# A change to a kernel

A Trainium2 kernel in Tile. Each change is traced through the code before it is run; then its result is given, and at the end why.

## The inputs

From the reference program:

~~~python
D_MODEL = 2048
BATCH = 1
SEQ = 512
DEPTH = 1
CONV_WIDTH = 3
CONV_GROUPS = 8
D_CONV = D_MODEL // 2
HGRN_HEADS = 8
HGRN_DK = 128
HGRN_DV = (D_MODEL // 2) // HGRN_HEADS
D_HGRN_K = HGRN_HEADS * HGRN_DK
D_HGRN_V = HGRN_HEADS * HGRN_DV
CHUNK = 64
D_FF = ((8 * D_MODEL // 3 + 255) // 256) * 256
N_MOD = 6
EPS = 1e-6
SPLITS = (D_CONV, D_CONV, D_CONV, D_HGRN_K, D_HGRN_K, D_HGRN_V, D_HGRN_V, D_MODEL, D_MODEL)
D_IN = sum(SPLITS)
kernel_name = "hybrid_conv_hgrn2_gated_merge_block"
_drawn_inputs = setup_inputs
def setup_inputs(seed: int = 0) -> dict:
    key = jax.random.key(seed)
    ks = jax.random.split(key, 20)
    def nrm(k, shape, fan_in):
        return jax.random.normal(k, shape, jnp.float32) * (fan_in ** -0.5)
    def gain(k, shape):
        return 1.0 + 0.02 * jax.random.normal(k, shape, jnp.float32)
    return {
        "x": jax.random.normal(ks[0], (BATCH, SEQ, D_MODEL), jnp.float32),
        "c": jax.random.normal(ks[1], (BATCH, D_MODEL), jnp.float32),
        "w_ada": nrm(ks[2], (DEPTH, D_MODEL, N_MOD * D_MODEL), D_MODEL) * 0.5,
        "b_ada": 0.02 * jax.random.normal(ks[3], (DEPTH, N_MOD * D_MODEL), jnp.float32),
        "norm_mix_g": gain(ks[4], (DEPTH, D_MODEL)),
        "w_in": nrm(ks[5], (DEPTH, D_MODEL, D_IN), D_MODEL),
        "conv_w": nrm(ks[6], (DEPTH, CONV_WIDTH, D_CONV), CONV_WIDTH),
        "lb_param": jax.random.normal(ks[7], (DEPTH + 1, D_HGRN_K), jnp.float32),
        "gnorm_g": gain(ks[8], (DEPTH, HGRN_DV)),
        "w_conv_out": nrm(ks[9], (DEPTH, D_CONV, D_MODEL), D_CONV),
        "w_hgrn_out": nrm(ks[10], (DEPTH, D_HGRN_V, D_MODEL), D_HGRN_V),
        "w_o": nrm(ks[11], (DEPTH, D_MODEL, D_MODEL), D_MODEL),
        "norm_ffn_g": gain(ks[12], (DEPTH, D_MODEL)),
        "w_ffn_gate": nrm(ks[13], (DEPTH, D_MODEL, D_FF), D_MODEL),
        "w_ffn_up": nrm(ks[14], (DEPTH, D_MODEL, D_FF), D_MODEL),
        "w_ffn_down": nrm(ks[15], (DEPTH, D_FF, D_MODEL), D_FF),
        "norm_final_g": gain(ks[16], (D_MODEL,)),
    }
def setup_inputs(seed=0):
    import zlib
    import numpy as np
    out = dict(_drawn_inputs(seed))
    spreads = {}
    factors = {'norm_mix_g': 7.437,
     'lb_param': 21.726,
     'gnorm_g': 200.0,
     'norm_ffn_g': 64.0,
     'norm_final_g': 24.111}
    for name, (base, spread) in spreads.items():
        noise = np.random.default_rng([zlib.crc32(name.encode()), seed]).standard_normal(out[name].shape)
        drawn = base * np.exp(spread * noise) if base else spread * noise
        out[name] = __import__('jax').numpy.asarray(drawn.astype(out[name].dtype))
    for name, factor in factors.items():
        out[name] = (out[name] * factor).astype(out[name].dtype)
    return out
~~~

## The kernel

This version passes the check below.

~~~python
from contextlib import ExitStack
import concourse.bass as bass
import concourse.tile as tile
from concourse import mybir
from concourse._compat import with_exitstack
F32 = mybir.dt.float32
F32R = mybir.dt.float32r
U32 = mybir.dt.uint32
AF = mybir.ActivationFunctionType
ALU = mybir.AluOpType
P = 128
T = 512
D = 2048
KC = 16
EPS = 1e-6
LEVELS = (32, 16, 8, 4, 2, 1)
NLV = len(LEVELS) + 1
LOOK = 2
COL_C = 0
COL_B = 16
COL_GM = 112
COL_GF = 128
COL_GL = 144
COL_GN = 160
COL_LB = 161
COL_CW = 177
NCOL = 201
GUARD_T = 2.0 ** -32
GUARD_A = 2.0 ** 64 - 2.0 ** 40
GUARD_C = -64.0 * 0.6931471805599453 / GUARD_A
@with_exitstack
def hybrid_block_kernel(ctx: ExitStack, tc: tile.TileContext, xt, cols, wam, war, win, wco, who, wo, wg, wu, wd,
                        cf, out):
    nc = tc.nc
    cp = ctx.enter_context(tc.tile_pool(name="const", bufs=1))
    ap_ = ctx.enter_context(tc.tile_pool(name="act", bufs=37))
    wp = ctx.enter_context(tc.tile_pool(name="wts", bufs=3))
    mm_ps = ctx.enter_context(tc.tile_pool(name="mmps", bufs=3, space=bass.MemoryType.PSUM))
    ax_ps = ctx.enter_context(tc.tile_pool(name="axps", bufs=2, space=bass.MemoryType.PSUM))
    cnt = [0]
    def nm(s):
        cnt[0] += 1
        return f"{s}{cnt[0]}"
    def act(dt=F32, shape=(P, 2, T)):
        return ap_.tile(list(shape), dt, tag="act", name=nm("a"))
    def aux(shape=(P, T)):
        return ax_ps.tile(list(shape), F32, tag="aux", name=nm("x"))
    def mmt(shape=(P, 2, T)):
        return mm_ps.tile(list(shape), F32, tag="mm", name=nm("m"))
    V, S, G, TE = nc.vector, nc.scalar, nc.gpsimd, nc.tensor
    cfs = cp.tile([P, 768 + 64 * NLV], F32, name="cfs")
    col = cp.tile([P, NCOL], F32, name="col")
    nc.sync.dma_start(col, cols)
    nc.sync.dma_start(cfs, cf)
    ident = cfs[:, 0:128]
    ones = cfs[:, 128:256]
    rmask = cfs[:, 256:768]
    cms = cfs[:, 768:768 + 64 * NLV].bitcast(U32).rearrange("p (l j) -> p l j", j=64)
    csil = cp.tile([P, KC], F32, name="csil")
    modc = cp.tile([P, 96], F32, name="modc")
    lbc = cp.tile([P, 64], F32, name="lbc")
    smat = cp.tile([P, 2, 4, P], F32, name="smat")
    rowt = cp.tile([P, T], F32, name="rowt")
    epsc = cp.tile([P, 1], F32, name="epsc")
    G.memset(epsc, EPS)
    G.memset(smat, 0.0)
    def flat(t):
        return t.rearrange("p a b -> p (a b)")
    wlist = []
    wstate = {"dma": 0, "prep": 0, "use": 0, "raw": {}, "hl": {}}
    def w_dma():
        i = wstate["dma"]
        if i >= len(wlist):
            return
        raw = wp.tile([P, 1024], F32, tag="raw", name=nm("wr"))
        nc.sync.dma_start(raw, wlist[i])
        wstate["raw"][i] = raw
        wstate["dma"] = i + 1
    def w_prep():
        i = wstate["prep"]
        if i >= len(wlist):
            return
        while wstate["dma"] <= i:
            w_dma()
        raw = wstate["raw"].pop(i)
        hi = wp.tile([P, 4, 256], F32R, tag="hi", name=nm("wh"))
        lo = wp.tile([P, 4, 256], F32R, tag="lo", name=nm("wl"))
        S.copy(flat(hi), raw)
        V.tensor_tensor(flat(lo), raw, flat(hi).bitcast(F32), op=ALU.subtract)
        wstate["hl"][i] = (hi, lo)
        wstate["prep"] = i + 1
    def next_w(look=LOOK):
        i = wstate["use"]
        while wstate["prep"] <= min(i + look, len(wlist) - 1):
            w_prep()
        while wstate["dma"] <= min(i + look + 1, len(wlist) - 1):
            w_dma()
        wstate["use"] = i + 1
        return wstate["hl"].pop(i)
    background = []
    def bg(n=1):
        for _ in range(n):
            while background:
                try:
                    next(background[0])
                    break
                except StopIteration:
                    background.pop(0)
    def drain():
        while background:
            bg()
    def split(src, eng=None):
        hi, lo = act(F32R), act(F32R)
        S.copy(flat(hi), flat(src))
        V.tensor_tensor(flat(lo), flat(src), flat(hi).bitcast(F32), op=ALU.subtract)
        return hi, lo
    def kslice(pairs, kc):
        hi, lo = pairs[kc // 2]
        return hi[:, kc % 2, :], lo[:, kc % 2, :]
    def mm3(ps, w, kc, n, a, first, last):
        hi, lo = w
        ah, al = a
        wh = hi[:, kc, n * P:(n + 1) * P]
        wl = lo[:, kc, n * P:(n + 1) * P]
        TE.matmul(ps, wh, ah, start=first, stop=False)
        TE.matmul(ps, wh, al, start=False, stop=False)
        TE.matmul(ps, wl, ah, start=False, stop=last)
    def proj(pairs, nkq, k0=0, nbg=1):
        ps = mmt()
        for kq in range(nkq):
            w = next_w()
            for kc in range(4):
                a = kslice(pairs, k0 + kq * 4 + kc)
                for n in range(2):
                    mm3(ps[:, n, :], w, kc, n, a, kq == 0 and kc == 0, kq == nkq - 1 and kc == 3)
            bg(nbg)
        return ps
    def rstd(ps, n):
        t = act()
        V_in = t[:, 0, :]
        S.activation(V_in, ps, AF.Sqrt, bias=epsc, scale=1.0 / n)
        V.reciprocal(t[:, 1, :], V_in)
        return t[:, 1, :]
    def bc2(a):
        return a.unsqueeze(1).to_broadcast([P, 2, T])
    def winblk(j):
        return [win[j, kq] for kq in range(4)]
    for kq in range(4):
        for j in (12, 16, 24):
            wlist.append(win[j, kq])
    for hp in range(4):
        if hp:
            wlist.extend(winblk(12 + hp) + winblk(16 + hp) + winblk(24 + hp))
        wlist.extend(winblk(20 + hp))
    for j in range(8):
        wlist.extend(winblk(36 + j))
    for j in range(8):
        wlist.extend([who[j, kq] for kq in range(2)])
    for j in range(4):
        wlist.extend(winblk(4 + j) + winblk(8 + j) + winblk(j))
    for j in range(8):
        wlist.extend(winblk(28 + j) + [wco[j, kq] for kq in range(2)])
    for j in range(8):
        wlist.extend([wo[j, kq] for kq in range(4)])
    FG = (3, 3, 2, 2, 1)
    g0 = 0
    for g in FG:
        for hpair in range(2 * g0, 2 * (g0 + g)):
            wlist.extend([wg[hpair, kq] for kq in range(4)])
            wlist.extend([wu[hpair, kq] for kq in range(4)])
        for j in range(8):
            wlist.extend([wd[j, kq] for kq in range(g0, g0 + g)])
        g0 += g
    S.activation(csil, col[:, COL_C:COL_C + KC], AF.Silu)
    c32 = act()
    c32v = flat(c32)[:, 0:KC * 32].rearrange("p (k m) -> p k m", m=32)
    V.tensor_copy(c32v, csil.unsqueeze(2).to_broadcast([P, KC, 32]))
    xn = []
    ms = aux()
    for j in range(8):
        xp = act()
        nc.sync.dma_start(xp, xt[j])
        sq = act()
        S.activation(flat(sq), flat(xp), AF.Square)
        for n in range(2):
            TE.matmul(ms, ones, sq[:, n, :], start=(j == 0 and n == 0), stop=(j == 7 and n == 1))
        xn.append(xp)
    rs = rstd(ms, D)
    for j in range(8):
        V.tensor_tensor(xn[j], xn[j], bc2(rs), op=ALU.mult)
    h = []
    pq, pf, pg = mmt(), mmt(), mmt()
    wq = None
    for n in range(KC):
        aps = aux()
        for kq in range(4):
            wt = act()
            nc.sync.dma_start(flat(wt), wam[n, kq])
            wv = flat(wt).rearrange("p (k n) -> p k n", k=4)
            for k in range(4):
                TE.matmul(aps[32 * k:32 * k + 32, 0:256], c32v[:, kq * 4 + k, :], wv[:, k, :],
                          start=(kq == 0), stop=(kq == 3), skip_group_check=True)
        arow = act()
        ar = flat(arow)[:, 0:256]
        S.copy(ar, aps[:, 0:256])
        tps = aux()
        for i in range(2):
            TE.transpose(tps[:, i * P:(i + 1) * P], ar[:, i * P:(i + 1) * P], ident)
        scol = cp.tile([P, 6], F32, name=nm("scol"), tag="scol", bufs=3)
        V.tensor_reduce(scol[:, 0:2], tps[:, 0:256].rearrange("p (i q r) -> p i q r", q=4, r=32)[:, :, :, 0],
                        axis=mybir.AxisListType.X, op=ALU.add)
        V.tensor_scalar(scol[:, 2:3], scol[:, 0:1], col[:, COL_B + 16 + n:COL_B + 17 + n], 1.0, op0=ALU.add, op1=ALU.add)
        V.tensor_tensor(scol[:, 3:4], scol[:, 2:3], col[:, COL_GM + n:COL_GM + n + 1], op=ALU.mult)
        V.tensor_tensor(scol[:, 4:5], scol[:, 1:2], col[:, COL_B + n:COL_B + n + 1], op=ALU.add)
        j, e = n // 2, n % 2
        if e == 0:
            hh, hl = act(F32R), act(F32R)
            h.append((hh, hl))
        V.tensor_scalar(xn[j][:, e, :], xn[j][:, e, :], scol[:, 3:4], scol[:, 4:5], op0=ALU.mult, op1=ALU.add)
        S.copy(hh[:, e, :], xn[j][:, e, :])
        V.tensor_tensor(hl[:, e, :], xn[j][:, e, :], hh[:, e, :].bitcast(F32), op=ALU.subtract)
        if n % 4 == 0:
            wq = [next_w(0) for _ in range(3)]
        for w, ps in zip(wq, (pq, pf, pg)):
            for m in range(2):
                mm3(ps[:, m, :], w, n % 4, m, kslice(h, n), n == 0, n == KC - 1)
    lt = lbc[:, 0:8]
    V.tensor_tensor(lt, col[:, COL_LB:COL_LB + 8], col[:, COL_LB + 8:COL_LB + 16], op=ALU.max)
    V.tensor_tensor(lbc[:, 8:16], col[:, COL_LB:COL_LB + 8], lt, op=ALU.subtract)
    V.tensor_tensor(lbc[:, 16:24], col[:, COL_LB + 8:COL_LB + 16], lt, op=ALU.subtract)
    S.activation(lbc[:, 8:24], lbc[:, 8:24], AF.Exp)
    V.tensor_tensor(lbc[:, 24:32], lbc[:, 8:16], lbc[:, 16:24], op=ALU.add)
    V.reciprocal(lbc[:, 32:40], lbc[:, 24:32])
    lbv = lbc[:, 40:48]
    olb = lbc[:, 48:56]
    V.tensor_tensor(lbv, lbc[:, 8:16], lbc[:, 32:40], op=ALU.mult)
    V.tensor_scalar(olb, lbv, -1.0, 1.0, op0=ALU.mult, op1=ALU.add)
    def vproj():
        ps = mmt((P, 4, 256))
        for kq in range(4):
            hi, lo = next_w()
            for kc in range(4):
                ah, al = kslice(h, kq * 4 + kc)
                f, l = kq == 0 and kc == 0, kq == 3 and kc == 3
                for t in range(4):
                    ts_ = slice(t * P, (t + 1) * P)
                    TE.matmul(ps[:, t, :], ah[:, ts_], hi[:, kc, :], start=f and t % 2 == 0, stop=False, skip_group_check=True)
                    TE.matmul(ps[:, t, :], al[:, ts_], hi[:, kc, :], start=False, stop=False, skip_group_check=True)
                    TE.matmul(ps[:, t, :], ah[:, ts_], lo[:, kc, :], start=False, stop=l, skip_group_check=True)
            bg()
        return ps
    def evac_qfg(hp, pq, pf, pg):
        E = act()
        S.activation(flat(E), flat(pf), AF.Exp, scale=-1.0)
        q = act()
        S.activation(flat(q), flat(pq), AF.Silu)
        sg = act()
        S.activation(flat(sg), flat(pg), AF.Silu)
        return q, E, sg
    def evac_v(ps):
        v = act(F32, (P, 4, 256))
        S.copy(flat(v), flat(ps))
        return v
    o_t = []
    def core(hp, q, E, sg, v):
        V.tensor_scalar(flat(E), flat(E), 2.0 ** 120, 1.0, op0=ALU.min, op1=ALU.add)
        yield
        f = act()
        for e in range(2):
            V.reciprocal(f[:, e, :], E[:, e, :])
            yield
        for e in range(2):
            hd = 2 * hp + e
            V.tensor_scalar(f[:, e, :], f[:, e, :], olb[:, hd:hd + 1], lbv[:, hd:hd + 1], op0=ALU.mult, op1=ALU.add)
        a = act()
        V.tensor_scalar(flat(a), flat(f), GUARD_T, GUARD_A, op0=ALU.is_lt, op1=ALU.mult)
        lf = act()
        V.scalar_tensor_tensor(flat(lf), flat(a), 1.0, flat(f), op0=ALU.add, op1=ALU.mult)
        S.activation(flat(lf), flat(lf), AF.Ln)
        V.scalar_tensor_tensor(flat(lf), flat(a), GUARD_C, flat(lf), op0=ALU.mult, op1=ALU.add)
        k = f
        V.tensor_scalar(flat(k), flat(f), -1.0, 1.0, op0=ALU.mult, op1=ALU.add)
        yield
        L = act()
        for e in range(2):
            V.tensor_tensor_scan(L[:, e, :], rmask, lf[:, e, :], 0.0, op0=ALU.mult, op1=ALU.add)
        yield
        for li in range(0, NLV, 2):
            xs = []
            for lv in range(li, min(li + 2, NLV)):
                if lv == NLV - 1:
                    xs.append((k, q))
                    continue
                m = LEVELS[lv]
                nb = 1024 // (2 * m)
                X = act()
                Lv = flat(L).rearrange("p (b j) -> p b j", j=2 * m)
                Xv = flat(X).rearrange("p (b j) -> p b j", j=2 * m)
                kv = flat(k).rearrange("p (b j) -> p b j", j=2 * m)
                qv = flat(q).rearrange("p (b j) -> p b j", j=2 * m)
                ref = Lv[:, :, m - 1:m].to_broadcast([P, nb, m])
                V.tensor_tensor(Xv[:, :, 0:m], ref, Lv[:, :, 0:m], op=ALU.subtract)
                V.tensor_tensor(Xv[:, :, m:2 * m], Lv[:, :, m:2 * m], ref, op=ALU.subtract)
                S.activation(flat(X), flat(X), AF.Exp)
                V.tensor_tensor(Xv[:, :, 0:m], Xv[:, :, 0:m], kv[:, :, 0:m], op=ALU.mult)
                V.tensor_tensor(Xv[:, :, m:2 * m], Xv[:, :, m:2 * m], qv[:, :, m:2 * m], op=ALU.mult)
                xs.append((X, X))
                yield
            for e in range(2):
                sp = aux((P, 2, 4, 64))
                for i, (xa, xb) in enumerate(xs):
                    for c in range(8):
                        pr = 64 * (c % 2)
                        tt = slice(c * 64, c * 64 + 64)
                        TE.matmul(sp[pr:pr + 64, i, c // 2, :], xa[:, e, tt], xb[:, e, tt], start=True, stop=True,
                                  skip_group_check=True)
                for i in range(len(xs)):
                    for pr in (0, 64):
                        V.copy_predicated(smat[pr:pr + 64, e, :, pr:pr + 64],
                                          cms[pr:pr + 64, li + i, :].unsqueeze(1).to_broadcast([64, 4, 64]),
                                          sp[pr:pr + 64, i, :, :])
                yield
        EA = act()
        S.activation(flat(EA), flat(L), AF.Exp)
        EB = act()
        Lc = flat(L).rearrange("p (c j) -> p c j", j=64)
        EBc = flat(EB).rearrange("p (c j) -> p c j", j=64)
        V.tensor_tensor(EBc, Lc[:, :, 63:64].to_broadcast([P, 16, 64]), Lc, op=ALU.subtract)
        S.activation(flat(EB), flat(EB), AF.Exp)
        gl = cp.tile([P, 24], F32, name=nm("gl"), tag="gl", bufs=2)
        EAc = flat(EA).rearrange("p (c j) -> p c j", j=64)
        EAd = flat(EA).rearrange("p (c z j) -> p c z j", z=2, j=64)
        V.tensor_copy(gl[:, 0:16], EAc[:, :, 63])
        glv = gl[:, 0:16].rearrange("p (c z) -> p c z", z=2)
        V.tensor_tensor(gl[:, 16:24], glv[:, :, 0], glv[:, :, 1], op=ALU.mult)
        V.tensor_tensor(flat(EA), flat(EA), flat(q), op=ALU.mult)
        V.tensor_tensor(flat(EB), flat(EB), flat(k), op=ALU.mult)
        yield
        for e in range(2):
            sp = aux((P, 4, 64))
            for c in range(4):
                TE.matmul(sp[0:64, c, :], EB[:, e, c * 128:c * 128 + 64], EA[:, e, c * 128 + 64:c * 128 + 128],
                          start=True, stop=True, skip_group_check=True)
            S.copy(smat[0:64, e, :, 64:128], sp[0:64, :, :])
        yield
        EBd = flat(EB).rearrange("p (c z j) -> p c z j", z=2, j=64)
        V.tensor_tensor(EAd[:, :, 1, :], EAd[:, :, 1, :], glv[:, :, 0:1].to_broadcast([P, 8, 64]), op=ALU.mult)
        V.tensor_tensor(EBd[:, :, 0, :], EBd[:, :, 0, :], glv[:, :, 1:2].to_broadcast([P, 8, 64]), op=ALU.mult)
        yield
        kT = act(F32, (P, 2, 3, P))
        st = act(F32, (P, 2, 3, P))
        for e in range(2):
            tp = aux((P, 3, P))
            for c in range(3):
                TE.transpose(tp[:, c, :], EB[:, e, c * P:(c + 1) * P], ident)
            S.copy(kT[:, e, :, :], tp)
        yield
        for e in range(2):
            kvp = aux((P, 3, P))
            for c in range(3):
                TE.matmul(kvp[:, c, :], kT[:, e, c, :], v[:, c, e * P:(e + 1) * P], start=True, stop=True)
            V.tensor_copy(st[:, e, 0, :], kvp[:, 0, :])
            for c in (1, 2):
                V.scalar_tensor_tensor(st[:, e, c, :], st[:, e, c - 1, :], gl[:, 16 + 4 * e + c:17 + 4 * e + c],
                                       kvp[:, c, :], op0=ALU.mult, op1=ALU.add)
        yield
        ot = act()
        for e in range(2):
            op = aux((P, 4, P))
            for c in range(4):
                TE.matmul(op[:, c, :], v[:, c, e * P:(e + 1) * P], smat[:, e, c, :], start=True, stop=(c == 0))
                if c:
                    TE.matmul(op[:, c, :], st[:, e, c - 1, :], EA[:, e, c * P:(c + 1) * P], start=False, stop=True)
            V.tensor_copy(ot[:, e, :], op.rearrange("p c j -> p (c j)"))
            yield
        sq = act()
        S.activation(flat(sq), flat(ot), AF.Square)
        for e in range(2):
            mp = aux()
            TE.matmul(mp, ones, sq[:, e, :], start=True, stop=True)
            r = rstd(mp, P)
            V.scalar_tensor_tensor(ot[:, e, :], ot[:, e, :], col[:, COL_GN:COL_GN + 1], r, op0=ALU.mult, op1=ALU.mult)
            yield
        V.tensor_tensor(flat(ot), flat(ot), flat(sg), op=ALU.mult)
        o_t[hp] = split(ot)
        yield
    for hp in range(4):
        o_t.append(None)
        if hp:
            pq = proj(h, 4)
            pf = proj(h, 4)
            pg = proj(h, 4)
        qeg = evac_qfg(hp, pq, pf, pg)
        v = evac_v(vproj())
        drain()
        background.append(core(hp, *qeg, v))
    mods_done = [0]
    def mods():
        for md in range(4):
            for b in range(4):
                acc = act(F32, (P, T))
                for s in range(8):
                    wt = wp.tile([P, 2, T], F32, tag="wm", name=nm("wm"), bufs=2)
                    nc.sync.dma_start(flat(wt), war[md * 4 + b, s])
                    for z in range(2):
                        kc = 2 * s + z
                        sc = csil[:, kc:kc + 1]
                        if kc == 0:
                            V.tensor_scalar(acc, wt[:, z, :], sc, None, op0=ALU.mult)
                        else:
                            V.scalar_tensor_tensor(acc, wt[:, z, :], sc, acc, op0=ALU.mult, op1=ALU.add)
                    yield
                rp = aux()
                TE.matmul(rp[32 * b:32 * b + 32, :], ones[:, 0:32], acc, start=True, stop=True)
                S.copy(rowt[32 * b:32 * b + 32, :], rp[32 * b:32 * b + 32, :])
            tp = aux((P, 4, P))
            for j in range(4):
                TE.transpose(tp[:, j, :], rowt[:, j * P:(j + 1) * P], ident)
            c0 = 32 + 16 * md
            V.tensor_tensor(modc[:, c0:c0 + 16].rearrange("p (b j) -> p b j", j=4),
                            tp.rearrange("p j (b r) -> p b j r", r=32)[:, :, :, 0],
                            col[:, COL_B + c0:COL_B + c0 + 16].rearrange("p (b j) -> p b j", j=4), op=ALU.add)
        V.tensor_scalar(modc[:, 64:80], modc[:, 64:80], 1.0, None, op0=ALU.add)
        V.tensor_tensor(modc[:, 64:80], modc[:, 64:80], col[:, COL_GF:COL_GF + 16], op=ALU.mult)
    m_t = []
    for j in range(8):
        ps = proj(h, 4, nbg=2)
        m = act()
        S.activation(flat(m), flat(ps), AF.Sigmoid)
        m_t.append(m)
    drain()
    background.append(mods())
    for j in range(8):
        ps = proj(o_t, 2)
        V.tensor_tensor(flat(m_t[j]), flat(m_t[j]), flat(ps), op=ALU.mult)
    u = []
    for j in range(4):
        ps = proj(h, 4)
        ac = act()
        S.copy(flat(ac), flat(ps))
        ps = proj(h, 4)
        V.tensor_tensor(flat(ac), flat(ac), flat(ps), op=ALU.mult)
        y = act()
        for e in range(2):
            cw = [col[:, COL_CW + 8 * t + 2 * j + e:COL_CW + 8 * t + 2 * j + e + 1] for t in range(3)]
            V.tensor_scalar(y[:, e, :], ac[:, e, :], cw[2], None, op0=ALU.mult)
            for t in (1, 0):
                d = 2 - t
                V.scalar_tensor_tensor(y[:, e, d:T], ac[:, e, 0:T - d], cw[t], y[:, e, d:T], op0=ALU.mult, op1=ALU.add)
        ps = proj(h, 4)
        V.tensor_tensor(flat(y), flat(y), flat(ps), op=ALU.mult)
        u.append(split(y))
    mg = [None] * 8
    NOW = 2
    for j in range(8):
        ps = proj(h, 4)
        sa = act()
        S.activation(flat(sa), flat(ps), AF.Sigmoid)
        if j == 7:
            for i in range(NOW, 7):
                mg[i] = split(m_t[i])
        ps = proj(u, 2)
        V.tensor_tensor(flat(sa), flat(sa), flat(ps), op=ALU.mult)
        V.tensor_tensor(flat(m_t[j]), flat(m_t[j]), flat(sa), op=ALU.add)
        if j < NOW or j == 7:
            mg[j] = split(m_t[j])
    def stats_add(accs, src):
        sq = act()
        S.activation(flat(sq), flat(src), AF.Square)
        if accs[0] is None:
            accs[0] = sq
        else:
            V.tensor_tensor(flat(accs[0]), flat(accs[0]), flat(sq), op=ALU.add)
    def stats_fin(accs):
        mp = aux()
        for n in range(2):
            TE.matmul(mp, ones, accs[0][:, n, :], start=(n == 0), stop=(n == 1))
        return rstd(mp, D)
    x1 = []
    accs = [None]
    for j in range(8):
        xp = act()
        nc.sync.dma_start(xp, xt[j])
        ps = proj(mg, 4)
        if j == 0:
            drain()
        for e in range(2):
            n = 2 * j + e
            V.scalar_tensor_tensor(xp[:, e, :], ps[:, e, :], modc[:, 32 + n:33 + n], xp[:, e, :], op0=ALU.mult, op1=ALU.add)
        stats_add(accs, xp)
        x1.append(xp)
    rs = stats_fin(accs)
    h2 = []
    for j in range(8):
        hf = act()
        for e in range(2):
            n = 2 * j + e
            V.scalar_tensor_tensor(hf[:, e, :], x1[j][:, e, :], modc[:, 64 + n:65 + n], rs, op0=ALU.mult, op1=ALU.mult)
            V.tensor_scalar(hf[:, e, :], hf[:, e, :], modc[:, 48 + n:49 + n], None, op0=ALU.add)
        h2.append(split(hf))
    g0 = 0
    accs = [None]
    for gi, g in enumerate(FG):
        hid = []
        for hpair in range(2 * g):
            ps = proj(h2, 4)
            sg = act()
            S.activation(flat(sg), flat(ps), AF.Silu)
            ps = proj(h2, 4)
            V.tensor_tensor(flat(sg), flat(sg), flat(ps), op=ALU.mult)
            hid.append(split(sg))
        for j in range(8):
            ps = proj(hid, g)
            for e in range(2):
                n = 2 * j + e
                V.scalar_tensor_tensor(x1[j][:, e, :], ps[:, e, :], modc[:, 80 + n:81 + n], x1[j][:, e, :],
                                       op0=ALU.mult, op1=ALU.add)
            if gi == len(FG) - 1:
                stats_add(accs, x1[j])
        g0 += g
    rs = stats_fin(accs)
    for j in range(8):
        for e in range(2):
            n = 2 * j + e
            V.scalar_tensor_tensor(x1[j][:, e, :], x1[j][:, e, :], col[:, COL_GL + n:COL_GL + n + 1], rs,
                                   op0=ALU.mult, op1=ALU.mult)
        nc.sync.dma_start(out[j], x1[j])
def _layout(inputs):
    import numpy as np
    def colm(v):
        return np.asarray(v).reshape(-1, P).T
    def wtile(w, n=256, k=4):
        K, N = w.shape
        r = w.reshape(K // (P * k), k, P, N // n, n).transpose(3, 0, 2, 1, 4)
        return np.ascontiguousarray(r).reshape(N // n, K // (P * k), P, k * n)
    g = {k: np.asarray(v) for k, v in inputs.items()}
    x = g["x"][0]
    a = {}
    a["xt"] = np.ascontiguousarray(x.T.reshape(8, 2, P, T).transpose(0, 2, 1, 3))
    a["cols"] = np.ascontiguousarray(np.concatenate(
        [colm(g["c"]), colm(g["b_ada"][0]), colm(g["norm_mix_g"][0]), colm(g["norm_ffn_g"][0]),
         colm(g["norm_final_g"]), colm(g["gnorm_g"][0]), colm(g["lb_param"][0]), colm(g["lb_param"][1]),
         colm(g["conv_w"][0])], axis=1))
    wa = g["w_ada"][0]
    sc = wa[:, D:2 * D].reshape(D, KC, P)
    sh = wa[:, 0:D].reshape(D, KC, P)
    a["wam"] = wtile(np.concatenate([sc, sh], axis=2).reshape(D, 2 * D))
    a["war"] = wtile(wa[:, 2 * D:], n=T, k=2)
    a["win"] = wtile(g["w_in"][0])
    a["wco"] = wtile(g["w_conv_out"][0])
    a["who"] = wtile(g["w_hgrn_out"][0])
    a["wo"] = wtile(g["w_o"][0])
    a["wg"] = wtile(g["w_ffn_gate"][0])
    a["wu"] = wtile(g["w_ffn_up"][0])
    a["wd"] = wtile(g["w_ffn_down"][0])
    cf = np.zeros((P, 768 + 64 * NLV), np.float32)
    cf[:, 0:128] = np.eye(P)
    cf[:, 128:256] = 1.0
    cf[:, 256:768] = (np.arange(T) % 64 != 0).astype(np.float32)[None]
    s = (np.arange(P) % 64)[:, None]
    t = np.arange(64)[None]
    for i, m in enumerate(LEVELS):
        cf[:, 768 + 64 * i:832 + 64 * i] = (s // (2 * m) == t // (2 * m)) & (s % (2 * m) < m) & (t % (2 * m) >= m)
    cf[:, 768 + 64 * (NLV - 1):] = s == t
    a["cf"] = cf
    return a
def kernel(**inputs):
    import numpy as _np
    import concourse.bacc as _bacc
    import concourse.tile as _tile
    from concourse import mybir as _mybir
    from concourse.bass_utils import run_bass_kernel_spmd as _run
    nc = _bacc.Bacc("TRN2", target_bir_lowering=False, num_devices=1)
    arrays, args = {}, []
    for name, a in _layout(inputs).items():
        a = _np.ascontiguousarray(a)
        arrays[f"in_{name}_dram"] = a
        args.append(nc.dram_tensor(f"in_{name}_dram", a.shape, _mybir.dt.from_np(a.dtype), kind="ExternalInput").ap())
    args.append(nc.dram_tensor("out_0_dram", (8, P, 2, T), F32, kind="ExternalOutput").ap())
    with _tile.TileContext(nc) as tc:
        hybrid_block_kernel(tc, *args)
    r = _run(nc, [arrays], core_ids=[0])
    o = _np.asarray(r.results[0]["out_0_dram"])
    return _np.ascontiguousarray(o.transpose(0, 2, 1, 3).reshape(D, T).T).reshape(1, T, D)
~~~

## The check

Each version is built for the chip and then run in the instruction-level simulator with its race detector on. The run must end, and the outputs must be finite and agree with the reference within bounds. A version can fail by a data race, a semaphore race, a deadlock, NaN or inf, wrong values, a read of memory that it has not written, or a refusal by the build. The simulator fills memory that was never written with NaN and refuses most reads of bytes that still belong to an earlier tile. Tile gives a tile its slot at its first write; tiles of one tag take their slots in the order in which the code first writes them, while other ready work may be reordered; a deadlock over slots is found when the kernel is built.

## Change 1, to the kernel above

~~~diff
--- before.py
+++ after.py
@@ -67,6 +67,7 @@
     def flat(t):
         return t.rearrange("p a b -> p (a b)")
     wlist = []
+    held = set()
     wstate = {"dma": 0, "prep": 0, "use": 0, "raw": {}, "hl": {}}
     def w_dma():
         i = wstate["dma"]
@@ -83,8 +84,11 @@
         while wstate["dma"] <= i:
             w_dma()
         raw = wstate["raw"].pop(i)
-        hi = wp.tile([P, 4, 256], F32R, tag="hi", name=nm("wh"))
-        lo = wp.tile([P, 4, 256], F32R, tag="lo", name=nm("wl"))
+        if i in held:
+            hi, lo = act(F32R, (P, 4, 256)), act(F32R, (P, 4, 256))
+        else:
+            hi = wp.tile([P, 4, 256], F32R, tag="hi", name=nm("wh"))
+            lo = wp.tile([P, 4, 256], F32R, tag="lo", name=nm("wl"))
         S.copy(flat(hi), raw)
         V.tensor_tensor(flat(lo), raw, flat(hi).bitcast(F32), op=ALU.subtract)
         wstate["hl"][i] = (hi, lo)
@@ -117,9 +121,11 @@
     def kslice(pairs, kc):
         hi, lo = pairs[kc // 2]
         return hi[:, kc % 2, :], lo[:, kc % 2, :]
-    def mm3(ps, w, kc, n, a, first, last):
+    ALL = slice(0, T)
+    HALF = (slice(0, T // 2), slice(T // 2, T))
+    def mm3(ps, w, kc, n, a, first, last, tok=ALL):
         hi, lo = w
-        ah, al = a
+        ah, al = a[0][:, tok], a[1][:, tok]
         wh = hi[:, kc, n * P:(n + 1) * P]
         wl = lo[:, kc, n * P:(n + 1) * P]
         TE.matmul(ps, wh, ah, start=first, stop=False)
@@ -135,11 +141,20 @@
                     mm3(ps[:, n, :], w, kc, n, a, kq == 0 and kc == 0, kq == nkq - 1 and kc == 3)
             bg(nbg)
         return ps
-    def rstd(ps, n):
-        t = act()
-        V_in = t[:, 0, :]
-        S.activation(V_in, ps, AF.Sqrt, bias=epsc, scale=1.0 / n)
-        V.reciprocal(t[:, 1, :], V_in)
+    def proj_tok(pairs, ws, tok):
+        ps = mmt()
+        last = len(ws) - 1
+        for kq, w in enumerate(ws):
+            for kc in range(4):
+                a = kslice(pairs, kq * 4 + kc)
+                for n in range(2):
+                    mm3(ps[:, n, tok], w, kc, n, a, kq == 0 and kc == 0, kq == last and kc == 3, tok)
+        return ps
+    def rstd(ps, n, t=None, tok=ALL):
+        if t is None:
+            t = act()
+        S.activation(t[:, 0, tok], ps, AF.Sqrt, bias=epsc, scale=1.0 / n)
+        V.reciprocal(t[:, 1, tok], t[:, 0, tok])
         return t[:, 1, :]
     def bc2(a):
         return a.unsqueeze(1).to_broadcast([P, 2, T])
@@ -147,6 +162,8 @@
         return [win[j, kq] for kq in range(4)]
     for kq in range(4):
         for j in (12, 16, 24):
+            if kq % 2:
+                held.add(len(wlist))
             wlist.append(win[j, kq])
     for hp in range(4):
         if hp:
@@ -161,14 +178,20 @@
     for j in range(8):
         wlist.extend(winblk(28 + j) + [wco[j, kq] for kq in range(2)])
     for j in range(8):
+        if j == 7:
+            held.update(range(len(wlist), len(wlist) + 4))
         wlist.extend([wo[j, kq] for kq in range(4)])
     FG = (3, 3, 2, 2, 1)
     g0 = 0
     for g in FG:
         for hpair in range(2 * g0, 2 * (g0 + g)):
+            if hpair == 0:
+                held.update(range(len(wlist), len(wlist) + 4))
             wlist.extend([wg[hpair, kq] for kq in range(4)])
             wlist.extend([wu[hpair, kq] for kq in range(4)])
         for j in range(8):
+            if g0 == 10:
+                held.update(range(len(wlist), len(wlist) + g))
             wlist.extend([wd[j, kq] for kq in range(g0, g0 + g)])
         g0 += g
     S.activation(csil, col[:, COL_C:COL_C + KC], AF.Silu)
@@ -176,22 +199,22 @@
     c32v = flat(c32)[:, 0:KC * 32].rearrange("p (k m) -> p k m", m=32)
     V.tensor_copy(c32v, csil.unsqueeze(2).to_broadcast([P, KC, 32]))
     xn = []
-    ms = aux()
+    accx = None
     for j in range(8):
         xp = act()
         nc.sync.dma_start(xp, xt[j])
         sq = act()
         S.activation(flat(sq), flat(xp), AF.Square)
-        for n in range(2):
-            TE.matmul(ms, ones, sq[:, n, :], start=(j == 0 and n == 0), stop=(j == 7 and n == 1))
+        if accx is None:
+            accx = sq
+        else:
+            V.tensor_tensor(flat(accx), flat(accx), flat(sq), op=ALU.add)
         xn.append(xp)
+    ms = aux()
+    for n in range(2):
+        TE.matmul(ms, ones, accx[:, n, :], start=(n == 0), stop=(n == 1))
     rs = rstd(ms, D)
-    for j in range(8):
-        V.tensor_tensor(xn[j], xn[j], bc2(rs), op=ALU.mult)
-    h = []
-    pq, pf, pg = mmt(), mmt(), mmt()
-    wq = None
-    for n in range(KC):
+    def mods_mm(n):
         aps = aux()
         for kq in range(4):
             wt = act()
@@ -200,12 +223,13 @@
             for k in range(4):
                 TE.matmul(aps[32 * k:32 * k + 32, 0:256], c32v[:, kq * 4 + k, :], wv[:, k, :],
                           start=(kq == 0), stop=(kq == 3), skip_group_check=True)
-        arow = act()
-        ar = flat(arow)[:, 0:256]
-        S.copy(ar, aps[:, 0:256])
+        arow = cp.tile([P, 256], F32, name=nm("arow"), tag="arow", bufs=2)
+        S.copy(arow, aps[:, 0:256])
+        return arow
+    def mods_h(n, arow):
         tps = aux()
         for i in range(2):
-            TE.transpose(tps[:, i * P:(i + 1) * P], ar[:, i * P:(i + 1) * P], ident)
+            TE.transpose(tps[:, i * P:(i + 1) * P], arow[:, i * P:(i + 1) * P], ident)
         scol = cp.tile([P, 6], F32, name=nm("scol"), tag="scol", bufs=3)
         V.tensor_reduce(scol[:, 0:2], tps[:, 0:256].rearrange("p (i q r) -> p i q r", q=4, r=32)[:, :, :, 0],
                         axis=mybir.AxisListType.X, op=ALU.add)
@@ -214,14 +238,23 @@
         V.tensor_tensor(scol[:, 4:5], scol[:, 1:2], col[:, COL_B + n:COL_B + n + 1], op=ALU.add)
         j, e = n // 2, n % 2
         if e == 0:
-            hh, hl = act(F32R), act(F32R)
-            h.append((hh, hl))
+            V.tensor_tensor(xn[j], xn[j], bc2(rs), op=ALU.mult)
+            h.append((act(F32R), act(F32R)))
+        hh, hl = h[j]
         V.tensor_scalar(xn[j][:, e, :], xn[j][:, e, :], scol[:, 3:4], scol[:, 4:5], op0=ALU.mult, op1=ALU.add)
         S.copy(hh[:, e, :], xn[j][:, e, :])
         V.tensor_tensor(hl[:, e, :], xn[j][:, e, :], hh[:, e, :].bitcast(F32), op=ALU.subtract)
+    h = []
+    pq, pf, pg = mmt(), mmt(), mmt()
+    wq = None
+    mods_h(0, mods_mm(0))
+    for n in range(KC):
         if n % 4 == 0:
             wq = [next_w(0) for _ in range(3)]
-        for w, ps in zip(wq, (pq, pf, pg)):
+        arow = mods_mm(n + 1) if n + 1 < KC else None
+        for i, (w, ps) in enumerate(zip(wq, (pq, pf, pg))):
+            if i == 1 and arow is not None:
+                mods_h(n + 1, arow)
             for m in range(2):
                 mm3(ps[:, m, :], w, n % 4, m, kslice(h, n), n == 0, n == KC - 1)
     lt = lbc[:, 0:8]
@@ -464,67 +497,98 @@
         V.tensor_tensor(flat(m_t[j]), flat(m_t[j]), flat(sa), op=ALU.add)
         if j < NOW or j == 7:
             mg[j] = split(m_t[j])
-    def stats_add(accs, src):
-        sq = act()
-        S.activation(flat(sq), flat(src), AF.Square)
-        if accs[0] is None:
-            accs[0] = sq
+    def evac_x1(j, ps, gcol, tok, accs, first):
+        xp = x1[j]
+        for e in range(2):
+            n = gcol + 2 * j + e
+            V.scalar_tensor_tensor(xp[:, e, tok], ps[:, e, tok], modc[:, n:n + 1], xp[:, e, tok], op0=ALU.mult, op1=ALU.add)
+        if accs is None:
+            return
+        if first:
+            S.activation(accs[:, :, tok], xp[:, :, tok], AF.Square)
         else:
-            V.tensor_tensor(flat(accs[0]), flat(accs[0]), flat(sq), op=ALU.add)
-    def stats_fin(accs):
+            sq = act()
+            S.activation(sq[:, :, tok], xp[:, :, tok], AF.Square)
+            V.tensor_tensor(accs[:, :, tok], accs[:, :, tok], sq[:, :, tok], op=ALU.add)
+    def stats_fin(accs, rt, tok):
         mp = aux()
         for n in range(2):
-            TE.matmul(mp, ones, accs[0][:, n, :], start=(n == 0), stop=(n == 1))
-        return rstd(mp, D)
+            TE.matmul(mp[:, tok], ones, accs[:, n, tok], start=(n == 0), stop=(n == 1))
+        return rstd(mp[:, tok], D, rt, tok)
+    def h2_tile(j, tok, rs):
+        if len(h2) <= j:
+            h2.append((act(F32R), act(F32R)))
+            h2y.append(act())
+        hi, lo = h2[j]
+        y = h2y[j]
+        for e in range(2):
+            n = 2 * j + e
+            V.scalar_tensor_tensor(y[:, e, tok], x1[j][:, e, tok], modc[:, 64 + n:65 + n], rs[:, tok],
+                                   op0=ALU.mult, op1=ALU.mult)
+            S.activation(hi[:, e, tok], y[:, e, tok], AF.Identity, bias=modc[:, 48 + n:49 + n])
+            V.scalar_tensor_tensor(lo[:, e, tok], y[:, e, tok], modc[:, 48 + n:49 + n], hi[:, e, tok].bitcast(F32),
+                                   op0=ALU.add, op1=ALU.subtract)
     x1 = []
-    accs = [None]
+    accs = None
+    rt = act()
+    h2, h2y = [], []
     for j in range(8):
         xp = act()
         nc.sync.dma_start(xp, xt[j])
-        ps = proj(mg, 4)
+        x1.append(xp)
         if j == 0:
-            drain()
-        for e in range(2):
-            n = 2 * j + e
-            V.scalar_tensor_tensor(xp[:, e, :], ps[:, e, :], modc[:, 32 + n:33 + n], xp[:, e, :], op0=ALU.mult, op1=ALU.add)
-        stats_add(accs, xp)
-        x1.append(xp)
-    rs = stats_fin(accs)
-    h2 = []
-    for j in range(8):
-        hf = act()
-        for e in range(2):
-            n = 2 * j + e
-            V.scalar_tensor_tensor(hf[:, e, :], x1[j][:, e, :], modc[:, 64 + n:65 + n], rs, op0=ALU.mult, op1=ALU.mult)
-            V.tensor_scalar(hf[:, e, :], hf[:, e, :], modc[:, 48 + n:49 + n], None, op0=ALU.add)
-        h2.append(split(hf))
+            accs = act()
+        if j < 7:
+            ps = proj(mg, 4)
+            if j == 0:
+                drain()
+            evac_x1(j, ps, 32, ALL, accs, j == 0)
+    ws = [next_w() for _ in range(4)]
+    psA = proj_tok(mg, ws, HALF[0])
+    psB = proj_tok(mg, ws, HALF[1])
+    evac_x1(7, psA, 32, HALF[0], accs, False)
+    rs = stats_fin(accs, rt, HALF[0])
+    for j in range(8):
+        h2_tile(j, HALF[0], rs)
+    ws = [next_w() for _ in range(4)]
+    gA = proj_tok(h2, ws, HALF[0])
+    evac_x1(7, psB, 32, HALF[1], accs, False)
+    rs = stats_fin(accs, rt, HALF[1])
+    for j in range(8):
+        h2_tile(j, HALF[1], rs)
+    gB = proj_tok(h2, ws, HALF[1])
     g0 = 0
-    accs = [None]
     for gi, g in enumerate(FG):
         hid = []
         for hpair in range(2 * g):
-            ps = proj(h2, 4)
             sg = act()
-            S.activation(flat(sg), flat(ps), AF.Silu)
+            if gi == 0 and hpair == 0:
+                S.activation(sg[:, :, HALF[0]], gA[:, :, HALF[0]], AF.Silu)
+                S.activation(sg[:, :, HALF[1]], gB[:, :, HALF[1]], AF.Silu)
+            else:
+                ps = proj(h2, 4)
+                S.activation(flat(sg), flat(ps), AF.Silu)
             ps = proj(h2, 4)
             V.tensor_tensor(flat(sg), flat(sg), flat(ps), op=ALU.mult)
             hid.append(split(sg))
-        for j in range(8):
-            ps = proj(hid, g)
-            for e in range(2):
-                n = 2 * j + e
-                V.scalar_tensor_tensor(x1[j][:, e, :], ps[:, e, :], modc[:, 80 + n:81 + n], x1[j][:, e, :],
-                                       op0=ALU.mult, op1=ALU.add)
-            if gi == len(FG) - 1:
-                stats_add(accs, x1[j])
+        if gi < len(FG) - 1:
+            for j in range(8):
+                evac_x1(j, proj(hid, g), 80, ALL, None, False)
+        else:
+            ws = [[next_w() for _ in range(g)] for j in range(8)]
+            accs = act()
+            for tok in HALF:
+                for j in range(8):
+                    evac_x1(j, proj_tok(hid, ws[j], tok), 80, tok, accs, j == 0)
+                rs = stats_fin(accs, rt, tok)
+                for j in range(8):
+                    ob = act()
+                    for e in range(2):
+                        n = 2 * j + e
+                        V.scalar_tensor_tensor(ob[:, e, tok], x1[j][:, e, tok], col[:, COL_GL + n:COL_GL + n + 1],
+                                               rs[:, tok], op0=ALU.mult, op1=ALU.mult)
+                    nc.sync.dma_start(out[j][:, :, tok], ob[:, :, tok])
         g0 += g
-    rs = stats_fin(accs)
-    for j in range(8):
-        for e in range(2):
-            n = 2 * j + e
-            V.scalar_tensor_tensor(x1[j][:, e, :], x1[j][:, e, :], col[:, COL_GL + n:COL_GL + n + 1], rs,
-                                   op0=ALU.mult, op1=ALU.mult)
-        nc.sync.dma_start(out[j], x1[j])
 def _layout(inputs):
     import numpy as np
     def colm(v):
~~~

### Trace

1. The hunks in order.
 - `held` set; `w_prep` takes hi/lo from tag "act" for held indices, else from the `wp` tags "hi"/"lo".
 - `mm3` gets `tok`; new `proj_tok` (one `mm` tile, half the columns); `rstd` takes a tile `t` and `tok`.
 - `held.add` for `win` kq 1 and 3, for `wo` j=7, for `wg` hpair 0, and for `wd` of the last group.
 - Input norm: `accx` sums squares on the Vector engine, then two matmuls; the `xn` scaling moves into `mods_h`.
 - `mods_mm`/`mods_h` split, `arow` in pool `const` (tag "arow", 2 bufs of 1 KiB), with n+1 interleaved into the matmuls of n.
 - Tail: `evac_x1`, `stats_fin` with tokens, `h2_tile` with `h2` and `h2y`, halved `wo` j=7, halved `wg` hpair 0, halved last `wd`, output via `ob`.
 - The act pool stays at `bufs=37`.

2. SBUF space, since `const` grows. act: 37*4096 = 151552. wp: raw, hi, lo at 3*4096 each = 36864, wm 8192. Sum 196608. const, rounded to 32 B: cfs 4864, col 832, csil 64, modc 384, lbc 256, smat 4096, rowt 2048, epsc 32, scol 96, gl 192, arow 2048 = 14912. Total 211520. The Trainium skill's SBUF page gives 224 KiB less 16 KiB, i.e. about 212992. It fits with about 1,300 bytes to spare.

3. First phase. Indices 0..2 (kq 0) use wp; 3..5 (kq 1) are held; 6..8 wp; 9..11 held. At n=4, `next_w(0)` takes 6 act slots, freed after the matmuls of n=7. At n=12 the live act tiles are c32 1, rs 1, `xn` at most 2, `h` at most 16, held 6, `wt` 4, about 30. No shortage of 37. `aps` rows 0..127 are written by the four 32-row matmuls before `S.copy(arow, aps[:, 0:256])`. `h[n]` is written by `mods_h(n)` before the matmuls of n: for n=0 by `mods_h(0, mods_mm(0))`, for n=1 between i=0 and i=1 of n=0, at n=15 `arow` is None and no call is made. Closed.

4. PSUM in that phase: `pq, pf, pg` hold all 3 `mm` slots of 2 banks; `aps` and `tps` rotate over 2 `aux` banks, each read before the next-but-one write. 6 + 2 = 8 banks. `ms` now starts after the eight squares and one accumulation group covers it. Closed.

5. New operands. `AF.Identity` with a [P,1] bias from SBUF is scale-and-bias on ScalarE. `lo` is `(y + bias) - hi`, a two-op Vector instruction with both tensors in SBUF; `hi` is the rounded y + bias, so hi + lo restores the value. `modc[:, 48..79]` comes from `mods`, drained at j=0. In `evac_x1` only `ps` is in PSUM. Halves of `psA` are read only in the `tok` that was written, and `gA`/`gB` likewise. Legal and defined.

6. Does the lookahead put held tiles live early? At `wo` j=7, `ws = [next_w() for _ in range(4)]` with LOOK=2: use of kq 2 preps `wg` hpair 0 kq 0, and use of kq 3 preps its kq 1. `held.update(range(len(wlist), len(wlist) + 4))` stands before the `wg` extend at hpair 0, so both are held: 4 act slots.

7. Slots at that point: `mg` 8 pairs = 16; `x1` 8 (the DMA for j=7 is already written); `accs` 1; `wo` j=7 held 4 pairs = 8; `wg` held 4. Sum 37. `rt` is created by `act()` but first written in `rstd`, so it has no slot yet. The sq of j=6 must be gone first, and its last reader, the add into `accs`, is earlier work. The `m_t`, `u` and `h` tiles are finished. So exactly 37 fits, with nothing spare.

8. Next in code order: `psA`, `psB` matmuls, which need no act slot. They are the last readers of `mg` (16) and of the `wo` held tiles (8), so 24 slots come free. Live: `x1` 8, `accs` 1, `wg` held 4 = 13. `evac_x1(7, psA, ...)` uses a sq and frees it by the add. `stats_fin(accs, rt, HALF[0])` writes `rt`: live 14.

9. Now `for j in range(8): h2_tile(j, HALF[0], rs)`. Each j does `h2.append((act(F32R), act(F32R)))` and `h2y.append(act())`, three tiles. First writes per j: y, hi, lo. Do the y tiles come free after each j? No: the second call, `h2_tile(j, HALF[1], rs)`, writes and reads the same `y = h2y[j]` at the other columns, so each stays live until then. hi and lo are read by `gA` and later by all `wg`/`wu` projections up to the end.

10. Count by hand. j=0: 14 + 3 = 17. j=3: 26. j=6: 35. j=7: y takes 36, hi takes 37, lo asks for slot 38. The pool has 37.

11. Can any of the 37 be freed before that write?
 - `x1[0..7]` are read by HALF[1] of `h2_tile` and by the residual adds to the end.
 - `accs` is written again by `evac_x1(7, psB, ..., HALF[1])`.
 - `rt` gets HALF[1] later in the same tile.
 - The four `wg` held tiles are read by `gA = proj_tok(h2, ws, HALF[0])` and again by `gB`. Their matmuls in `gB`, kq 0 and 1, read HALF[1] of `h2[0]` to `h2[3]`, which waits for the HALF[1] statistics.
 - `h2y[0..7]` wait for HALF[1], whose statistics need a sq slot, and that tile is first written after `h2[7]` lo.

 Each release depends on an instruction that needs a slot ordered behind the waiting one. That is a closed cycle.

12. Might reordering help? Other ready work may move, but first writes of one tag keep code order, and the HALF[1] y writes need `rs` of HALF[1], which needs the second sq, behind lo. Even without the early prep, the full set is 8 + 1 + 1 + 24 + 8 = 42 against 37, because `ws` for `wg` takes 8 held tiles before `gA` ends. The cycle stands on every schedule.

13. Remaining places. Last group g=1: `hid` is 2 pairs, `x1` 8, `wd` held 16, accs, rt, sq and `ob` transient. `h2` is finished except where earlier projections still run, so about 32 fits. `held` for `wd` at g0 == 10 matches FG (3+3+2+2 = 10). Output halves cover 0..255 and 256..511. Nothing there fails earlier.

14. Weighing: space, PSUM, operand legality and first-phase ordering close. The act slot count fails certainly, at lo of `h2[7]`. A slot deadlock is found at build time, before any simulated value exists, so a deadlock is the forecast.

Verdict before the run: it deadlocks (chance of passing: 4 in 100).

### Result

The version deadlocked.

~~~text
DeadlockException: Deadlock detected!
Tile wr1409_10914 (needed by I-10915, InstDMACopy from kernel.py::77) is waiting for a slot of tag 'raw' of pool 'wts' (bufs=3); all of that tag's slots are held by wr1357_10322, wr1388_10604, wr1406_10884.
Tile wh1407_10910 (needed by I-10912, InstTensorCopy from kernel.py::92) is waiting for a slot of tag 'hi' of pool 'wts' (bufs=3); all of that tag's slots are held by wh1392_10612, wh1395_10618, wh1404_10880.
Tile a1384_10592 (needed by I-10596, InstTensorScalarPtr from kernel.py::529) is waiting for a slot of tag 'act' of pool 'act' (bufs=37); all of that tag's slots are held by a1217_9319, a1218_9320, a1219_9322, a1255_9530, a1270_9658, a1285_9786, a1300_9914, a1315_10042, a1330_10170, a1345_10298, a1352_10312, a1353_10313, a1355_10318, a1356_10319, a1362_10528, a1363_10529, a1364_10530, a1365_10537, a1366_10538, a1367_10539, a1368_10546, a1369_10547, a1370_10548, a1371_10555, a1372_10556, a1373_10557, a1374_10564, a1375_10565, a1376_10566, a1377_10573, a1378_10574, a1379_10575, a1380_10582, a138 [cut]
If the tiles on a line above must be live at the same time, raise bufs= for their tag or give some of them another tag.
  line 644, in kernel: with _tile.TileContext(nc) as tc:
~~~

## Trying a fix

Step 10 found it: `a1384` is `lo` of `h2[7]`, refused among 37 `act` holders; the list is cut. `y` needs one call's lifetime, not `h2y`'s. `rt` slips likewise: held to the last norm, it makes the sixth `hid` split want 8+1+16+10+3 = 38.

~~~diff
--- before.py
+++ after.py
@@ -519,7 +519,6 @@
         if len(h2) <= j:
             h2.append((act(F32R), act(F32R)))
-            h2y.append(act())
         hi, lo = h2[j]
-        y = h2y[j]
+        y = act()
         for e in range(2):
             n = 2 * j + e
@@ -532,5 +531,5 @@
     accs = None
     rt = act()
-    h2, h2y = [], []
+    h2 = []
     for j in range(8):
         xp = act()
@@ -577,4 +576,5 @@
         else:
             ws = [[next_w() for _ in range(g)] for j in range(8)]
+            rt = act()
             accs = act()
             for tok in HALF:
~~~

Each `y` now ends at its `lo`. With all of `wg` hpair 0 held, 8+1+1+16+8 = 34 slots leave three for `sq` and `y`. A fresh `rt` lets the first one go, so the sixth `hid` split needs 8+16+10+3 = 37, exactly the pool. The last group holds less once `h2` ends. SBUF space is unchanged. The remaining risk is that exact fit and the tail's values, which no run has yet reached. Chance of passing: 87 in 100.

The patched version passed the check.

The pass confirms that the first deadlock is gone and that the tail's values hold; the patched version was not run on a chip. The patch cures the fault and keeps the halved tail, adding two short-lived `y` tiles per j instead of one kept one. The `rt = act()` line was not tested alone, so its need rests on the count; passing `None` for `rt` in the last `stats_fin` would also give fresh tiles.

## Why change 1 failed

The deciding rule is stated with the check: first writes of one tag keep code order, so a tile that waits for a slot holds back every later first write of that tag. Before the change, each `hf` ended once `split` had read it, and no half came back to it.

The second overcommitment rests on another rule: a tile keeps its slot until its last use, idle phases included. Before the change, the `rs` tile of the second norm was free before the first FFN group filled the pool to exactly 37; the last norm took a new tile.

On a chip. The build stops while the instructions are being ordered, so no program exists and nothing reaches a chip.

The trace in hindsight. Step 10 decided it, with step 11 closing every release. The prefetch of step 6 and the 42 of step 12 recount, as does step 2's 211520. Step 13 looked only at the last group and so passed over the first group of 3, where a live `rt` makes 38; the patched version fits there with exactly 37. The result settles the doubt whether the scheduler could reorder around the cycle: it could not.

To carry over. When a change processes tokens in halves with tiles of one tag, count at each first write, against `bufs`, every tile that cannot be released before that write: those that the second half still reads or writes, and prefetched weights too. A statistics tile reused in a later phase also counts in every phase between.
